# A change to a kernel

A Trainium2 kernel in raw Bass. Each change is traced through the code before it is run; then its result is given, and at the end why.

## The inputs

From the reference program:

~~~python
D_MODEL = 1024
BATCH = 1
SEQ = 512
DEPTH = 1
N_META = 16
EPS = 1e-6
ATT_HEADS = 8
ATT_HEAD_DIM = 64
ATT_WIDTH = ATT_HEADS * ATT_HEAD_DIM
Q_BLOCK = 128
HGRN_HEADS = 8
HGRN_K = 128
HGRN_V = 128
HGRN_KEY_WIDTH = HGRN_HEADS * HGRN_K
HGRN_WIDTH = HGRN_HEADS * HGRN_V
HGRN_CHUNK = 64
N_GROUPS = 4
EXPERTS_PER_GROUP = 8
N_EXPERTS = N_GROUPS * EXPERTS_PER_GROUP
TOP_K = 2
EXPERT_FF = 512
MOE_BLOCK = 128
IN_SIZES = (ATT_WIDTH, ATT_WIDTH, ATT_WIDTH, ATT_HEADS, HGRN_KEY_WIDTH, HGRN_KEY_WIDTH, HGRN_WIDTH, HGRN_WIDTH, D_MODEL, D_MODEL)
IN_WIDTH = sum(IN_SIZES)
D_FF = 2816
FOURIER_GROUPS = 8
FOURIER_GROUP_DIM = 64
D_FOURIER = FOURIER_GROUPS * FOURIER_GROUP_DIM
D_SCONV = 512
SCONV_WIDTH = 3
DN_HEADS = 4
DN_HEAD_DIM = 128
D_DN = DN_HEADS * DN_HEAD_DIM
DN_CONV_WIDTH = 3
CHUNK = 64
N_BRANCH = 3
PROJ_SIZES = (D_FOURIER, 3 * D_SCONV, 3 * D_DN, D_DN, 2 * DN_HEADS, 2 * DN_HEADS, N_BRANCH * D_MODEL)
_drawn_inputs = setup_inputs
def setup_inputs(seed=0):
    out = dict(first_inputs(seed))
    for name, value in second_inputs(seed + 1).items():
        if name != "x":
            out[name + "_2"] = value
    return out
def setup_inputs(seed=0):
    import zlib
    import numpy as np
    out = dict(_drawn_inputs(seed))
    spreads = {}
    factors = {'hgrn_norm_w': 3.416, 'b_router_group': 6.093, 'b_router_expert': 4.662, 'dn_norm_2': 3.91}
    for name, (base, spread) in spreads.items():
        noise = np.random.default_rng([zlib.crc32(name.encode()), seed]).standard_normal(out[name].shape)
        drawn = base * np.exp(spread * noise) if base else spread * noise
        out[name] = jnp.asarray(drawn.astype(out[name].dtype))
    for name, factor in factors.items():
        out[name] = (out[name] * factor).astype(out[name].dtype)
    return out
~~~

## The kernel

This version passes the check below. Parts that the changes do not touch are left out, as marked.

~~~python
from contextlib import ExitStack
import numpy as np
import concourse.bass as bass
from concourse import mybir
F32 = mybir.dt.float32
F32R = mybir.dt.float32r
I32 = mybir.dt.int32
U32 = mybir.dt.uint32
ALU = mybir.AluOpType
ACT = mybir.ActivationFunctionType
AX = mybir.AxisListType.X
MUL, ADD, SUB, MAX = ALU.mult, ALU.add, ALU.subtract, ALU.max
D, NM, S, L = 1024, 16, 512, 528
HF = 264
FF, NE, EFF = 2816, 32, 512
CAP = 64
NOV = 16
NBLK = NE + NOV
# ... lines 19 to 33 left out
    at, n = {}, 0
    for name, w in widths.items():
        at[name] = n
        n += w
    return at, n
VEC, NVEC = offsets(VECW)
CON, NCON = offsets(CONW)
# ... lines 41 to 83 left out
    def __init__(self, sem, base, engine):
        self.sem, self.base, self.n, self.engine = sem, base, 0, engine
    def next(self):
        self.n += 1
        return self.sem
    def landing(self):
        self.n += 16
        return self.sem
    def at(self, n):
        return self.sem, self.base + n
    def last(self):
        return self.sem, self.base + self.n
class Signals:
    def __init__(self, nc):
        self.nc, self.idle, self.open, self.count = nc, {}, [], 0
    def take(self, engine, name):
# ... lines 100 to 102 left out
        else:
            self.count += 1
            sem, base = self.nc.alloc_semaphore(f"{engine}_{name}{self.count}"), 0
# ... lines 106 to 108 left out
    def pe(self, name):
        return self.take("pe", name)
    def dve(self, name):
        return self.take("dve", name)
    def act(self, name):
        return self.take("act", name)
# ... lines 115 to 120 left out
    def close(self, kept=()):
        for s in self.open:
            if s not in kept:
                self.idle[s.engine].append((s.sem, s.base + s.n))
        self.open = list(kept)
# ... lines 126 to 128 left out
        self.P, self.V, self.A, self.G, self.SP = nc.tensor, nc.vector, nc.scalar, nc.gpsimd, nc.sync
        self.sig = Signals(nc)
        self.ps = nc.alloc_psum_tensor("ps", [128, 8, 512], F32).ap()
# ... lines 132 to 135 left out
        self.places, self.loads, self.idle_landed = [], 0, []
        self.lend(*self.both("ring", [128, NSLOT, SLOT]))
        sb = self.sb
        con, vec = sb("con", [128, NCON]), sb("vec", [128, NVEC])
        self.con_all, self.vec_all = con, vec
        self.con = {n: con[:, CON[n]:CON[n] + w] for n, w in CONW.items()}
        self.vec = {n: vec[:, VEC[n]:VEC[n] + w] for n, w in VECW.items()}
        self.ident = self.con["id"]
        self.wf, self.wr = sb("wf", [128, 8, 8]), sb("wr", [128, 8, 36])
        self.hT = sb("hT", [128, 8, L])
        self.uT, self.ul = self.both("uT", [128, 8, L])
        self.sq, self.rb = sb("sq", [128, 2, L]), sb("rb", [128, L])
        self.fin, self.eps2 = sb("fing", [128, 2, 8]), sb("eps2", [128, 1])
        self.ones, self.eps, self.warm = sb("o1", [128, 128]), sb("eps", [128, 1]), sb("warm", [128, 1])
        self.vrow = nc.dram_tensor("vrow", [S, D], F32, kind="Internal").ap()
    def sb(self, name, shape, dt=F32):
        return self.nc.alloc_sbuf_tensor(name, shape, dt).ap()
    def both(self, name, shape, st=None):
        at = -(-self.nc.sbuf_base // 32) * 32
        x = st.enter_context(self.nc.sbuf_tensor(name, shape, F32)).ap() if st else self.sb(name, shape)
        return x, self.nc.alloc_sbuf_tensor_at(name + "r", shape, F32R, offset=at).ap()
    def at(self, name, shape, offset, dt=F32):
        return self.nc.alloc_sbuf_tensor_at(name, shape, dt, offset=offset).ap()
    def high(self, st, name):
        self.uh = st.enter_context(self.nc.sbuf_tensor(name, [128, 8, L], F32R)).ap()
    def mm(self, out, lhsT, rhs, start, stop):
        return self.P.matmul(out, lhsT, rhs, start=start, stop=stop, skip_group_check=True)
    def tr(self, out, in_):
        n = in_.shape[0]
        return self.P.transpose(out, in_, self.ident[:n, :n])
# ... lines 166 to 176 left out
    def give(self, banks, *values):
        for b in banks:
            self.until[b] = values
    def pair(self, n=3):
        b = 2 * (self.turn % n)
        self.turn += 1
        self.take(b, b + 1)
        return b
# ... lines 185 to 245 left out
    ins = []
# ... lines 247 to 259 left out
class Norm:
    def __init__(self, k, r0, gathered=False):
        self.k, self.r0, self.n = k, r0, L - r0
        self.gathered = k.sig.dve("gathered") if gathered else None
        sig = k.sig
        self.square, self.sumsq, self.log, self.root = sig.act("square"), sig.pe("sumsq"), sig.act("log"), sig.act("root")
        self.scaled = sig.dve("scaled")
        self.sigs = [self.square, self.sumsq, self.log, self.root, self.scaled] + ([self.gathered] if gathered else [])
# ... lines 268 to 305 left out
        rb = k.rb[:, 0:n]
# ... lines 307 to 312 left out
        k.A.activation(rb, rb, ACT.Exp, scale=-0.5).then_inc(self.root.next(), 1)
    def scale_dve(self, x, w, out, m, *values):
        k = self.k
        after(k.V, *values)
        if m == 0:
            k.V.wait_ge(*self.root.at(1))
        k.V.scalar_tensor_tensor(out=out[:, m, self.r0:L], in0=x[:, m, self.r0:L], scalar=w[m],
                                 in1=k.rb[:, 0:self.n], op0=MUL, op1=MUL).then_inc(self.scaled.next(), 1)
# ... lines 321 to 326 left out
class Entry:
    def __init__(self, k, r0, gains, y, hi, lo, ahead):
        self.k, self.r0, self.n, self.gains, self.W = k, r0, L - r0, gains, ahead
        self.y, self.hi, self.lo = y, hi, lo
        sig = k.sig
        self.parts = Parts(k, "e")
        self.square, self.log, self.root = sig.act("square"), sig.act("log"), sig.act("root")
        self.gathered, self.sumsq = sig.dve("gathered"), sig.pe("sumsq")
        self.sigs = [self.parts.high, self.parts.low, self.square, self.gathered, self.sumsq, self.log, self.root]
# ... lines 336 to 342 left out
        k.V.scalar_tensor_tensor(out=self.lo[:, m, c], in0=k.hT[:, m, c], scalar=self.gains[m],
                                 in1=self.hi[:, m, c].bitcast(F32), op0=MUL, op1=SUB).then_inc(self.parts.low.next(), 1)
# ... lines 345 to 364 left out
    def root_act(self):
        k, n = self.k, self.n
        rb = k.rb[:, 0:n]
        k.table(ACT.Ln)
        k.A.wait_ge(*self.sumsq.at(1))
        k.A.activation(two(rb) if n > 512 else rb, k.wide(6) if n > 512 else k.ps[:, 7, 0:n], ACT.Ln, bias=k.eps[:, 0:1],
                       scale=1.0 / D).then_inc(self.log.next(), 1)
        k.A.wait_ge(*self.log.at(1))
        k.A.activation(rb, rb, ACT.Exp, scale=-0.5).then_inc(self.root.next(), 1)
class Split:
    def __init__(self, k, name):
        self.k, self.place, self.size, self.before = k, [], [], {}
        self.cast, self.rest, self.used = k.sig.act("cast" + name), k.sig.dve("rest" + name), k.sig.pe("used" + name)
        self.sigs = [self.cast, self.rest, self.used]
# ... lines 379 to 403 left out
        self.before[i] = j
# ... lines 405 to 411 left out
class Parts:
    def __init__(self, k, name):
        self.k, self.high, self.low = k, k.sig.act("high" + name), k.sig.dve("low" + name)
# ... lines 415 to 418 left out
        V, h = self.k.V, h.bitcast(F32)
# ... lines 420 to 426 left out
    k.ld_wf, k.ld_wr = k.sig.dma("wf"), k.sig.dma("wr")
# ... lines 428 to 438 left out
class FirstNorm:
    def __init__(self, k):
        self.k, self.n = k, Norm(k, 0)
        self.parts = Parts(k, "u1")
    def act(self, W):
        k = self.k
        for m in range(8):
            self.n.square_act(k.hT, m, k.ld_h[m // 2].last())
        W.cast_act(0)
        W.cast_act(1)
        self.n.root_act()
        for m in range(8):
            self.n.high_act(self.parts, m)
    def pe(self):
        for m in range(8):
            self.n.sum_pe(m)
    def dve(self, read, W):
        k = self.k
        W.rest_dve(0)
        W.rest_dve(1)
        for m in range(10):
            if m < 8:
                self.n.scale_dve(k.hT, [k.vec["mix"][:, i:i + 1] for i in range(8)], k.uT, m, k.ld_h[m // 2].last())
            if m >= 2:
                self.n.low_dve(self.parts, m - 2, read.at(m - 1))
class Attention:
    TODO = [(p, j, q) for p in range(4) for j in range(2) for q in range(4)]
    def __init__(self, k, st, norm, parts, oaT):
        self.ahead = None
        self.k, self.norm, self.parts, self.oaT = k, norm, parts, oaT
        sb = lambda name, shape: st.enter_context(k.nc.sbuf_tensor(name, shape, F32)).ap()
# ... lines 470 to 472 left out
        self.prob, self.probT = sb("P", [128, 3, L]), sb("PT", [128, 3, 5, 128])
        self.sm = sb("sm", [128, 3, 4])
        sig = k.sig
# ... lines 476 to 483 left out
        self.sigs = [self.value, self.o_out, self.turn_dve]
        self.W = Split(k, "a")
        k.lend(*k.both("amore", [128, 3, SLOT], st))
        self.bank = {}
# ... lines 488 to 494 left out
        k, P = self.k, self.k.P
# ... lines 496 to 514 left out
        k, W = self.k, self.W
# ... lines 516 to 529 left out
        P = k.P
# ... lines 531 to 538 left out
        k, P = self.k, self.k.P
# ... lines 540 to 553 left out
        k, P = self.k, self.k.P
# ... lines 555 to 562 left out
        k, P = self.k, self.k.P
# ... lines 564 to 577 left out
        k, A = self.k, self.k.A
# ... lines 579 to 584 left out
        A.activation(f1, f1, ACT.Exp, scale=-1.0).then_inc(g.next(), 1)
        A.wait_ge(*g.last())
        A.activation(f1, f1, ACT.Ln, bias=1.0).then_inc(g.next(), 1)
# ... lines 588 to 611 left out
        k, A, i = self.k, self.k.A, p % 2
        W = self.W
# ... lines 614 to 628 left out
        k, V = self.k, self.k.V
# ... lines 630 to 669 left out
        k, V, i = self.k, self.k.V, p % 2
# ... lines 671 to 677 left out
        k, G = self.k, self.k.G
# ... lines 679 to 683 left out
class Branch:
    def __init__(self, k, st, oaT):
        self.k, self.oaT = k, oaT
        self.gt = st.enter_context(k.nc.sbuf_tensor("gt", [128, 2, S], F32)).ap()
        sig = k.sig
        self.prod = sig.pe("bprod")
        self.sigm, self.mixed = sig.act("bsigm"), sig.dve("bmixed")
        self.part, self.chunk, self.bank = {}, {}, {}
    def load(self, W, m):
        k = self.k
        self.W = W
# ... lines 695 to 698 left out
        k, P = self.k, self.k.P
# ... lines 700 to 718 left out
    def act(self, m):
        k, A, i = self.k, self.k.A, self.part[m]
        self.W.ahead_act(i)
        for _ in range(7):
            yield 1
        k.table(ACT.Tanh)
        A.wait_ge(*self.W.used.at(i + 1))
        A.activation(self.gt[:, m % 2, :], k.ps[:, self.bank["gate", m], :], ACT.Tanh,
                     scale=0.5).then_inc(self.sigm.next(), 1)
        for _ in range(4):
            yield 1
    def dve(self, m):
        k, V = self.k, self.k.V
        self.W.ahead_dve(self.part[m])
        for _ in range(11):
            yield 1
        V.wait_ge(*self.sigm.at(m + 1))
        V.wait_ge(*self.prod.at(m + 1))
        if m == 0:
            V.wait_ge(*k.spilled.last())
        V.scalar_tensor_tensor(out=k.hT[:, m, NM:L], in0=self.gt[:, m % 2, :], scalar=1.0,
                               in1=k.ps[:, self.bank["prod", m], :], op0=ADD, op1=MUL).then_inc(self.mixed.next(), 1)
class Fill:
    def __init__(self):
        self.rest = []
# ... lines 744 to 752 left out
class Hgrn:
    def __init__(self, k, st, oh, branch, W, part, ahead):
        self.k, self.oh, self.branch, self.ahead = k, oh, branch, ahead
        sb = lambda name, shape: st.enter_context(k.nc.sbuf_tensor(name, shape, F32)).ap()
# ... lines 757 to 764 left out
        sig = k.sig
# ... lines 766 to 770 left out
        self.d_exp, self.kdt_out, self.o_sq, self.root = (sig.act(n) for n in ("hdexp", "hkdt", "hosq", "hroot"))
# ... lines 772 to 777 left out
        self.sigs = [self.fin, branch.mixed, branch.sigm, self.root]
        self.W, self.part = W, part
        self.bank = {}
        self.np = self.nr = 0
    def pair(self):
        b = 2 * (self.np % 2)
        self.np += 1
        self.k.take(b, b + 1)
        return b
    def row(self):
        b = 4 + self.nr % 2
        self.nr += 1
        self.k.take(b)
        return b
# ... lines 792 to 799 left out
        G = self.k.G
        G.memset(self.Kl, 0.0).then_inc(self.zero.next(), 1)
        G.memset(self.sc, 0.0).then_inc(self.zero.next(), 1)
    def pe(self):
        fill = Fill()
        for h in range(10):
            fill.rest += ([self.project_pe(h)] if h < 8 else []) + [self.branch.pe(m, self.pair) for m in BESIDE[h]]
            for n in range(8 if h else 0):
                if h < 9:
                    self.level_pe(h - 1, n)
                fill(STEPS[h][0])
                if h >= 2:
                    self.output_pe(h - 2, n)
                fill(STEPS[h][1])
            fill(1000)
    def product_pe(self, n, h, r0, free):
        k, W = self.k, self.W
        wh, wl = W.halves_pe(self.part[n, h])
        self.bank[n, h] = b = self.pair()
# ... lines 819 to 828 left out
        k, P = self.k, self.k.P
# ... lines 830 to 841 left out
        k, P, i = self.k, self.k.P, h % 2
# ... lines 843 to 867 left out
        k, P, i, i3 = self.k, self.k.P, h % 2, h % 3
# ... lines 869 to 893 left out
        A, lbv = self.k.A, self.lbv
# ... lines 895 to 922 left out
        k, A, i, i3 = self.k, self.k.A, h % 2, h % 3
# ... lines 924 to 949 left out
        A, i = self.k.A, h % 2
# ... lines 951 to 963 left out
        k, A, i = self.k, self.k.A, h % 2
# ... lines 965 to 968 left out
        k, A, i = self.k, self.k.A, h % 2
# ... lines 970 to 1040 left out
    def level_dve(self, h, n):
# ... lines 1042 to 1044 left out
        if n < 7:
            nb = S // (2 * hs)
            blocks = lambda x: x.rearrange("p (n x) -> p n x", n=nb)
            B, d3 = blocks(bb[:, NM:L]), blocks(self.dd[:, n % 2, :])
# ... lines 1049 to 1083 left out
        nb = 64 // hs
# ... lines 1085 to 1092 left out
    def output_dve(self, h, n):
# ... lines 1094 to 1106 left out
        if n == 7:
            rb = k.rb[:, 0:S]
            V.wait_ge(*self.root.at(h + 1))
            V.scalar_tensor_tensor(out=rb, in0=self.g[:, i3, :], scalar=1.0, in1=rb, op0=ADD, op1=MUL).then_inc(
                self.gn.next(), 1)
            V.wait_ge(*self.gn.last())
# ... lines 1113 to 1125 stand in the diff
    def product_pe(self, i, xh, xl, r0, first, free):
        k = self.k
# ... lines 1128 to 1130 left out
        k.give((b, b + 1), free)
    def pe(self):
        k = self.k
        for m in range(8):
            self.product_pe(2 * m, k.uh, k.ul, NM, None, self.sigm.at(m + 1))
# ... lines 1136 to 1142 stand in the diff
            W.ahead_act(2 * m)
            k.table(ACT.Tanh)
# ... lines 1145 to 1147 left out
            A.activation(self.gt[:, m % 2, :], k.ps[:, self.bank[2 * m], :], ACT.Tanh, scale=0.5).then_inc(
                self.sigm.next(), 1)
            if m == 0:
                for x in range(8):
                    self.po.high_act(self.oh[:, x, :], self.oH[:, x, :])
            W.ahead_act(2 * m + 1)
        for m in range(8):
            self.pm.high_act(k.hT[:, m, NM:L], k.uh[:, m, NM:L], self.mixed.at(m + 1), W.used.at(16), scale=0.5)
        for m in range(8):
# ... lines 1157 to 1163 stand in the diff
            i = m % 2
            W.ahead_dve(2 * m)
            if m == 0:
                for x in range(8):
                    self.po.low_dve(self.oh[:, x, :], self.oH[:, x, :], self.oL[:, x, :], x)
# ... lines 1169 to 1175 left out
            V.tensor_tensor(k.hT[:, m, NM:L], self.gt[:, i, :], k.hT[:, m, NM:L], ADD).then_inc(self.mixed.next(), 1)
# ... lines 1177 to 1194 left out
def block1(k):
    loads = [k.ld_vec, k.ld_con, k.ld_wf, k.ld_wr]
    with ExitStack() as st:
        k.high(st, "buh")
        oaT = st.enter_context(k.nc.sbuf_tensor("oaT", [128, 4, S], F32)).ap()
        with ExitStack() as st2:
# ... lines 1201 to 1210 left out
            att.act()
            att.dve()
# ... lines 1213 to 1218 stand in the diff
            W2 = Split(k, "m1")
            rec = Hgrn(k, st2, oh, branch, W, part, W2)
            k.spill1 = k.nc.dram_tensor("hspill1", [128, 8, L], F32, kind="Internal").ap()
            k.spilled = k.sig.pdma("spilled")
            k.G.dma_start(k.spill1, k.hT).then_inc(k.spilled.landing(), 16)
            rec.pool()
            rec.sp()
            for w, n in (("w_oh", 8), ("w_o", 4)):
                for m in range(n):
                    for x in range(2):
                        W2.load(k.a[w][m, :, 1024 * x:1024 * x + 1024])
            rec.pe()
            rec.act()
            rec.dve()
# ... lines 1233 to 1251 stand in the diff
        self.nb, self.io = sb("rnb", [128, 3, 32]), sb("rio", [128, 64])
# ... lines 1253 to 1266 stand in the diff
        self.gated, self.indexed, self.blocks = (sig.dve(n) for n in ("gated", "indexed", "blocks"))
        self.spread, self.given = sig.dve("spread"), sig.dve("given")
        self.rows = [sig.pdma(f"rows{i}") for i in range(4)]
# ... lines 1270 to 1289 stand in the diff
        self.bank["rank"] = b = k.pair()
        flat = lambda x: x.rearrange("p a e -> p (a e)")
        k.mm(k.ps[:, b, 0:128], k.con["u"], flat(self.e2), True, False)
        P.wait_ge(*self.summed.at(4))
        k.mm(k.ps[:, b, 32:128], k.ones, flat(self.pre[:, 0:3, :]), False, True)
        ins = k.mm(k.ps[:, b + 1, 0:32], k.ones, self.pre[:, 3, :], True, True)
        ins.then_inc(self.rank.next(), 1)
        k.give((b, b + 1), self.ranked.at(1))
        P.wait_ge(*self.placed.at(1))
# ... lines 1299 to 1305 left out
        P.wait_ge(*self.spread.at(1))
        for h in range(2):
            for j in range(8):
                ins = k.mm(k.ps[64 * h:64 * h + 64, b + 1, 0:NBLK], self.R[:, j, :], self.G[:, j, :], j == 0, j == 7)
        ins.then_inc(self.pick.next(), 1)
        k.give((b, b + 1), self.given.at(3))
    def row_pe(self, i):
        k = self.k
# ... lines 1314 to 1332 stand in the diff
        A.wait_ge(*self.gdiff.at(1))
        A.activation(gd, gd, ACT.Exp).then_inc(self.gexp.next(), 1)
# ... lines 1335 to 1338 left out
        A.activation(v2, v2, ACT.Exp).then_inc(self.vexp.next(), 1)
        self.row_act(3)
    def pool(self):
        k, G = self.k, self.k.G
# ... lines 1343 to 1349 stand in the diff
        V.tensor_tensor(eq, eq, w, MUL).then_inc(s.next(), 1)
        V.wait_ge(*s.last())
        V.tensor_reduce(m, eq, AX, MAX).then_inc(s.next(), 1)
# ... lines 1353 to 1372 stand in the diff
        up = lambda x, n: x.unsqueeze(2).to_broadcast([128, 4, n])
        row = lambda x, n: x[:, 0:n].unsqueeze(1).to_broadcast([128, 4, n])
        g1, gx, gd = (self.g4[:, j, :].rearrange("p (a c) -> p a c", a=4) for j in range(3))
        V.wait_ge(*self.biased.at(1))
        V.tensor_reduce(gm, gl, AX, MAX).then_inc(s.next(), 1)
        V.wait_ge(*s.last())
        V.tensor_tensor(gd, gl, up(gm, 4), SUB).then_inc(self.gdiff.next(), 1)
        V.tensor_tensor(gx, gl, up(gm, 4), ALU.is_equal).then_inc(s.next(), 1)
        self.first_dve(g1, gx, row(down, 4))
        V.wait_ge(*self.gexp.at(1))
        V.tensor_reduce(gsum, gd, AX, ADD).then_inc(s.next(), 1)
# ... lines 1384 to 1401 left out
        V.tensor_tensor(e2, ee, up(v2, 32), ALU.is_equal).then_inc(s.next(), 1)
        self.first_dve(oh[:, 1], e2, row(down, 32))
        V.tensor_tensor(v2, v2, v1, SUB).then_inc(self.vdiff.next(), 1)
        V.wait_ge(*self.vexp.at(1))
# ... lines 1406 to 1409 left out
        V.tensor_tensor(self.gate[:, 0, :], v1, pg, MUL).then_inc(self.gated.next(), 1)
        V.wait_ge(*self.gated.last())
        V.tensor_tensor(self.gate[:, 1, :], v2, self.gate[:, 0, :], MUL).then_inc(self.gated.next(), 1)
        V.wait_ge(*s.last())
        V.tensor_tensor(e2, oh[:, 0], oh[:, 1], ADD).then_inc(self.both.next(), 1)
        V.wait_ge(*self.both.at(1))
        V.tensor_copy(self.pre[:, 0, :], e2[:, 0, :]).then_inc(self.summed.next(), 1)
# ... lines 1417 to 1483 stand in the diff
        V.tensor_copy(self.tokens, k.ps[0:64, b, 0:NBLK]).then_inc(self.given.next(), 1)
        V.wait_ge(*self.pick.at(2))
        V.tensor_copy(self.pair, k.ps[:, b + 1, NBLK:NBLK + NE // 2]).then_inc(self.given.next(), 1)
        V.tensor_copy(self.gates, k.ps[:, b + 1, 0:NBLK]).then_inc(self.given.next(), 1)
        self.nxt.meta_dve()
        V.tensor_tensor(self.cmp, end[0:1].unsqueeze(1).to_broadcast([1, NOV, 32]),
                        iota[0:1, 0:NOV].unsqueeze(2).to_broadcast([1, NOV, 32]), ALU.is_le).then_inc(s.next(), 1)
        V.wait_ge(*s.last())
        V.tensor_reduce(self.ovf, self.cmp, AX, ADD).then_inc(s.next(), 1)
        V.wait_ge(*s.last())
        V.tensor_scalar(self.ov[:, 1:1 + NOV], self.ovf, NE - 1.0, None, ALU.min).then_inc(self.blocks.next(), 1)
        V.tensor_copy(self.ov[:, 0:1], end[0:1, 31:32]).then_inc(self.blocks.next(), 1)
class Experts:
    def __init__(self, k, st, route, more, free, nxt, ahead):
        self.nxt, self.ahead = nxt, ahead
        self.k, self.route, self.xg, self.idx = k, route, route.xg, route.idx
# ... lines 1500 to 1507 stand in the diff
        self.chunk0 = k.loads
# ... lines 1509 to 1687 left out
class Overflow:
    def __init__(self, k, st, route):
# ... lines 1690 to 1695 left out
        sem = lambda n: Sig(k.nc.alloc_semaphore("over_" + n), 0, n)
# ... lines 1697 to 1767 left out
    def act(self):
        k, A = self.k, self.k.A
        A.wait_ge(*self.into.at(4))
        A.activation(self.hb[:, 0, :], k.ps[0:64, 1, :], ACT.Silu).then_inc(self.silu.next(), 1)
# ... lines 1772 to 1793 left out
class BlockEnd:
    def __init__(self, k):
# ... lines 1796 to 1854 left out
    def dve(self, exp, W):
# ... lines 1856 to 1869 left out
        for m in range(8):
            sq, w = self.squares[:, m, :], k.fin[:, 0, m:m + 1]
# ... lines 1872 to 1883 left out
    def pe(self, exp):
        self.exp = exp
        for m in range(6):
            exp.to_pe(4 * NE - 8 + m)
# ... lines 1888 to 1910 left out
    def mean_pe(self):
# ... lines 1912 to 1914 left out
        k.mm(k.ps[:, b, :], k.ones, self.squares[:, 0, :], True, True).then_inc(self.mean.next(), 1)
        k.give((b, b + 1), self.rlog.at(1))
    def late_act(self):
# ... lines 1918 to 1920 left out
        k.A.activation(r, k.ps[:, self.bank, :], ACT.Ln, bias=k.eps[:, 0:1], scale=1.0 / D).then_inc(self.rlog.next(), 1)
        k.A.wait_ge(*self.rlog.at(1))
        k.A.activation(r, r, ACT.Exp, scale=-0.5).then_inc(self.rroot.next(), 1)
    def late_dve(self, m):
        k, h = self.k, self.k.hT[:, m, NM:L]
# ... lines 1926 to 1936 stand in the diff
        route.dve()
        route.pool()
        with ExitStack() as st2:
            exp = Experts(k, st2, route, 10, free, end, W)
# ... lines 1941 to 1944 left out
            for eng in (k.P, k.V, k.A, k.G, k.SP):
                eng.wait_ge(*route.blocks.last())
# ... lines 1947 to 1963 left out
class Ffn:
    NT = [8, 8, 6]
    def __init__(self, k, st, name, r0, norm, W, w_fi, w_fo, gain1, nxt, free):
# ... lines 1967 to 1989 left out
    def row(self, x):
        return two(x) if self.r0 == 0 else x
# ... lines 1992 to 2003 left out
    def give(self, b, value):
        self.k.give((b, b + 1) if self.r0 == 0 else (b,), value)
# ... lines 2006 to 2161 left out
def ffn(k, name, r0, norm, W, g1, nxt, kept, free, ahead=None):
# ... lines 2163 to 2184 left out
class Decays:
    def __init__(self, k, st):
# ... lines 2187 to 2269 left out
class ConvFourier:
    def __init__(self, k, st, norm, gains, sc, fo, dec):
# ... lines 2272 to 2463 left out
class Gates:
    def __init__(self, k, st, sc, fo):
        self.k, self.sc, self.fo = k, sc, fo
        self.gt = st.enter_context(k.nc.sbuf_tensor("mgt", [128, 2, S], F32)).ap()
        self.gd = k.nc.dram_tensor("gspill", [128, 8, S], F32, kind="Internal").ap()
        sig = k.sig
        self.prod, self.sigm, self.sent = sig.pe("gprod"), sig.act("gsigm"), sig.pdma("gsent")
        self.f_out, self.s_mul, self.s_out = sig.dve("gf"), sig.dve("gsmul"), sig.dve("gs")
        self.part, self.chunk, self.bank = {}, {}, {}
# ... lines 2473 to 2502 left out
    def pe(self, m, pair):
        k, c = self.k, self.chunk[m]
        yield from self.gate_pe("f", m, pair, self.sigm.at(3 * m + 1))
        yield from self.gate_pe("s", m, pair, self.sigm.at(3 * m + 2))
        w = k.chunk(c)
        k.P.wait_ge(*k.there(c))
        yield from self.out_pe("F", m, tiles(kt(w[:, 0:512], 4), 4), self.fo, 0, pair, self.f_out.at(m + 1))
        yield from self.out_pe("S", m, tiles(kt(w[:, 512:1024], 4), 4), self.sc, NM, pair, self.s_mul.at(m + 1))
        yield from self.gate_pe("d", m, pair, self.sigm.at(3 * m + 3))
    def act(self, m):
        k, A, W, gt = self.k, self.k.A, self.W, self.gt
# ... lines 2514 to 2534 left out
    def dve(self, m):
        k, V, W, gt = self.k, self.k.V, self.W, self.gt
# ... lines 2537 to 2572 left out
class DeltaNet:
    def __init__(self, k, st, dn, dec, gates):
# ... lines 2575 to 2631 left out
    def pair(self):
        self.nb += self.nb % 2
        b = self.nb % 4
        self.nb += 2
        self.k.take(b, b + 1)
        return b
# ... lines 2638 to 2651 left out
    def at(self, x, d, n):
        return x[:, d, C2 * n:C2 * n + C2]
    def row(self, b):
        return self.k.ps[0:C2, b:b + 2, 0:HF]
# ... lines 2656 to 3134 left out
    def step_dve(self, h, step, d, fill):
# ... lines 3136 to 3146 left out
        S = self.Sd[:, d, :]
# ... lines 3148 to 3190 left out
class MixerEnd:
    def __init__(self, k, st, dn, gates, net, gains, nxt):
# ... lines 3193 to 3314 left out
def mixer(k, norm, nxt, kept):
    with ExitStack() as st:
# ... lines 3317 to 3319 left out
        with ExitStack() as st2:
            con = ConvFourier(k, st2, norm, gain(k, 2), sc, fo, dec)
# ... lines 3322 to 3340 left out
        end = MixerEnd(k, st, dn, gates, net, gain(k, 3), nxt)
        end.first_pool(net)
        free = [s.last() for s in net.sigs + [gates.sent, k.spilled]]
# ... lines 3344 to 3358 left out
def layout(i):
# ... lines 3360 to 3365 left out
    vec = np.zeros((128, NVEC), np.float32)
# ... lines 3367 to 3424 left out
    return {n: np.ascontiguousarray(v) for n, v in o.items()}
def program(nc, a, out):
# ... lines 3427 to 3435 stand in the diff
        ffn(k, "1", 0, norm, W, 1, mixed, kept, free, lambda: ConvFourier.load(k, conv))
        second = lambda: Entry(k, NM, gain(k, 4), k.at("mgb", [128, 8, L], 147424), k.uh,
                               k.at("ful2", [128, 8, L], 116928, F32R), Split(k, "f2"))
        last, free = mixer(k, mixed, second, kept)
# ... lines 3440 to 3454 left out
~~~

## The check

Each version is built for the chip and then run in the instruction-level simulator with its race detector on. The run must end, and the outputs must be finite and agree with the reference within bounds. A version can fail by a data race, a semaphore race, a deadlock, NaN or inf, wrong values, a read of memory that it has not written, or a refusal by the build. The simulator fills memory that was never written with NaN and refuses most reads of bytes that still belong to an earlier tile.

## Change 1, to the kernel above

~~~diff
--- before.py
+++ after.py
@@ -1113,13 +1113,14 @@
             V.scalar_tensor_tensor(out=self.oh[:, h, :], in0=self.oo[:, i, :], scalar=self.hn, in1=rb, op0=MUL,
                                    op1=MUL).then_inc(self.fin.next(), 1)
 class MixOut:
-    def __init__(self, k, st, oh, gt, nrm, W):
-        self.k, self.oh, self.gt, self.nrm, self.W = k, oh, gt, nrm, W
+    def __init__(self, k, st, oh, oh_at, gt, nrm, W):
+        self.k, self.oh, self.oh_at, self.gt, self.nrm, self.W = k, oh, oh_at, gt, nrm, W
         sb = lambda n: st.enter_context(k.nc.sbuf_tensor(n, [128, 8, S], F32R)).ap()
         self.oH, self.oL = sb("moh"), sb("mol")
         self.po, self.pm = Parts(k, "mo"), Parts(k, "mm")
         sig = k.sig
         self.sigm, self.gated, self.mixed, self.h_out = sig.act("msigm"), sig.dve("mgated"), sig.dve("mmixed"), sig.dve("mh")
+        self.gained, self.logits, self.lg_out = sig.act("gained"), sig.pe("logits"), sig.dve("lgT")
         self.back = sig.pdma("hback")
         self.sigs = [self.h_out, self.nrm.square, self.W.used]
         self.bank = {}
@@ -1136,7 +1137,25 @@
             self.product_pe(2 * m + 1, self.oH, self.oL, 0, None if m else self.po.low, self.gated.at(m + 1))
         for m in range(8):
             self.product_pe(16 + m, k.uh, k.ul, NM, None if m else self.pm.low, self.h_out.at(m + 1))
+        k.P.wait_ge(*k.ld_wr.last())
+        self.lg_bank = b = k.pair()
+        for m in range(0, 4, 2):
+            self.logits_pe(m)
         self.nrm.gathered_pe()
+        for m in range(4, 8, 2):
+            self.logits_pe(m)
+        k.give((b, b + 1), self.lg_out.at(2))
+    def logits_pe(self, m):
+        k, b = self.k, self.lg_bank
+        for h in range(2):
+            k.P.wait_ge(*self.gained.at(m + h + 1))
+            k.mm(k.ps[64 * h:64 * h + 36, b, :], k.wr[:, m + h, :], self.oh[:, m + h, :], m == 0, m == 6).then_inc(
+                self.logits.next(), 1)
+    def gain_act(self, m):
+        k = self.k
+        k.A.wait_ge(*self.h_out.at(m + 1))
+        k.A.activation(self.oh[:, m, :], k.hT[:, m, NM:L], ACT.Copy, scale=k.vec["ffn"][:, m:m + 1]).then_inc(
+            self.gained.next(), 1)
     def act(self):
         k, A, W = self.k, self.k.A, self.W
         for m in range(8):
@@ -1157,7 +1176,9 @@
             W.ahead_act(16 + m)
             if m:
                 self.nrm.square_act(k.hT, m - 1, self.h_out.at(m))
+                self.gain_act(m - 1)
         self.nrm.square_act(k.hT, 7, self.h_out.at(8))
+        self.gain_act(7)
     def dve(self):
         k, V, W = self.k, self.k.V, self.W
         for m in range(8):
@@ -1213,6 +1234,7 @@
             att.pool()
             k.join(*att.sigs, *k.ld_h, k.ld_con)
             k.sig.close(loads + W.sigs)
+        oh_at = k.nc.sbuf_base
         oh = st.enter_context(k.nc.sbuf_tensor("oh", [128, 8, S], F32)).ap()
         with ExitStack() as st2:
             branch = Branch(k, st, oaT)
@@ -1233,19 +1255,18 @@
             k.join(*rec.sigs, k.spilled)
             k.sig.close(loads + W2.sigs)
         norm = Norm(k, NM, True)
-        mix = MixOut(k, st, oh, branch.gt, norm, W2)
+        mix = MixOut(k, st, oh, oh_at, branch.gt, norm, W2)
         mix.pe()
         mix.act()
         mix.dve()
         mix.pool()
         k.join(*mix.sigs)
-        k.sig.close(loads + norm.sigs)
-    return norm, [s.last() for s in mix.sigs]
+        k.sig.close(loads + norm.sigs + [mix.gained, mix.logits, mix.lg_out])
+    return mix, [s.last() for s in mix.sigs]
 class Route:
-    def __init__(self, k, st, norm, nxt):
-        self.k, self.norm, self.nxt = k, norm, nxt
+    def __init__(self, k, st, mix, nxt):
+        self.k, self.mix, self.norm, self.nxt = k, mix, mix.nrm, nxt
         sb = lambda name, shape, dt=F32: st.enter_context(k.nc.sbuf_tensor(name, shape, dt)).ap()
-        self.xg = sb("xg", [128, 4, D])
         self.lg, self.oh = sb("lg", [128, 4, 36]), sb("roh", [128, 2, 4, 32])
         self.ee, self.e2, self.pre = sb("ree", [128, 4, 32]), sb("re2", [128, 4, 32]), sb("rpre", [128, 4, 32])
         self.g4, self.s = sb("rg4", [128, 3, 16]), sb("rs", [128, 16, 8])
@@ -1253,14 +1274,21 @@
         self.gate = sb("gate", [128, 2, 4])
         self.R, self.B, self.G = sb("rR", [128, 8, 64]), sb("rB", [128, 8, NBLK]), sb("rG", [128, 8, NBLK])
         self.tokens, self.pair, self.gates = sb("rtok", [64, NBLK]), sb("rpair", [128, NE // 2]), sb("rgates", [128, NBLK])
-        self.row = sb("rrow", [128, S])
+        self.row, self.rt = sb("rrow", [128, S]), sb("rroot", [128, 4])
         self.idx, self.ov = sb("idx", [64, NBLK], U32), k.at("ov", [1, 1 + NOV], 229280, I32)
-        self.cmp, self.ovf = sb("rcmp", [1, NOV, 32]), sb("rovf", [1, NOV])
-        self.lgT, self.to = sb("lgT", [36, S]), sb("eto", [128, 2, S], F32R)
+        self.ovf = sb("rovf", [1, NOV])
+        self.lgT, self.ac = sb("lgT", [36, S]), sb("eact", [128, 2, 512])
+        self.lgT2 = k.sq[0:36, 0, 0:S]
+        self.cmp = self.lgT[0:1, 0:32 * NOV].rearrange("p (n e) -> p n e", n=NOV)
+        self.xT, self.hT = sb("exT", [128, 2, 8, 64]), sb("ehT", [128, 2, 4, 64])
+        sb("rpad", [128, (mix.oh_at - k.nc.sbuf_base) // 4])
+        self.raw, self.xg = mix.oh, sb("xg", [128, 4, D])
+        self.sent = k.uT.rearrange("p a c -> p (a c)")[:, 0:4 * D].rearrange("p (i d) -> p i d", i=4)
         sig = k.sig
-        self.logits, self.lturn, self.rturn = sig.pe("logits"), sig.pe("lturn"), sig.pe("rturn")
+        self.lturn, self.rturn, self.tturn = sig.pe("lturn"), sig.pe("rturn"), sig.pe("rootturn")
         self.rank, self.pick = sig.pe("rank"), sig.pe("pick")
-        self.lg_out, self.gexp, self.vexp, self.rowed = (sig.act(n) for n in ("lgT", "gexp", "vexp", "row"))
+        self.lg_out, self.rooted = mix.lg_out, sig.act("rooted")
+        self.gexp, self.vexp, self.rowed = (sig.act(n) for n in ("gexp", "vexp", "row"))
         self.biased, self.gdiff, self.vdiff, self.both = (sig.dve(n) for n in ("biased", "gdiff", "vdiff", "both"))
         self.summed = sig.dve("rsummed")
         self.step, self.ranked, self.placed = sig.dve("step"), sig.dve("ranked"), sig.dve("placed")
@@ -1270,20 +1298,18 @@
         self.bank = {}
     def pe(self):
         k, P = self.k, self.k.P
-        P.wait_ge(*k.ld_wr.last())
-        self.bank["logits"] = b = k.pair()
-        for m in range(8):
-            P.wait_ge(*self.norm.scaled.at(m + 1))
-            ins = k.mm(k.ps[0:36, b, :], k.wr[:, m, :], k.uT[:, m, NM:L], m == 0, m == 7)
-        ins.then_inc(self.logits.next(), 1)
-        k.give((b, b + 1), self.lg_out.at(1))
         self.row_pe(0)
-        P.wait_ge(*self.lg_out.at(1))
         self.bank["lturn"] = b = k.pair()
+        P.wait_ge(*self.norm.root.at(1))
         for i in range(4):
-            ins = k.tr(k.ps[:, b, 36 * i:36 * i + 36], self.lgT[:, 128 * i:128 * i + 128])
+            ins = k.mm(k.ps[:, b + 1, i:i + 1], k.rb[0:1, 128 * i:128 * i + 128], k.ones[0:1, 0:1], True, True)
+        ins.then_inc(self.tturn.next(), 1)
+        P.wait_ge(*self.lg_out.at(2))
+        for i in range(4):
+            for h, lgT in enumerate((self.lgT, self.lgT2)):
+                ins = k.mm(k.ps[:, b, 36 * i:36 * i + 36], lgT[:, 128 * i:128 * i + 128], k.ident[0:36, 0:36], h == 0, h == 1)
         ins.then_inc(self.lturn.next(), 1)
-        k.give((b, b + 1), self.biased.at(1))
+        k.give((b, b + 1), self.biased.at(1), self.rooted.at(1))
         for i in range(1, 4):
             self.row_pe(i)
         P.wait_ge(*self.both.at(1))
@@ -1314,19 +1340,21 @@
         self.bank["row", i] = b = k.pair()
         for x in range(8):
             ins = k.tr(k.ps[:, b + x // 4, 128 * (x % 4):128 * (x % 4) + 128],
-                       k.uT[:, x, NM + 128 * i:NM + 128 * i + 128])
+                       self.raw[:, x, 128 * i:128 * i + 128])
         ins.then_inc(self.rturn.next(), 1)
         k.give((b, b + 1), self.rowed.at(2 * i + 2))
     def row_act(self, i):
         A, ps, b = self.k.A, self.k.ps, self.bank["row", i]
         A.wait_ge(*self.rturn.at(i + 1))
-        A.copy(self.xg[:, i, 0:512], ps[:, b, :]).then_inc(self.rowed.next(), 1)
-        A.copy(self.xg[:, i, 512:1024], ps[:, b + 1, :]).then_inc(self.rowed.next(), 1)
+        for j in range(2):
+            A.activation(self.sent[:, i, 512 * j:512 * j + 512], ps[:, b + j, :], ACT.Copy, scale=self.rt[:, i:i + 1]).then_inc(
+                self.rowed.next(), 1)
     def act(self):
         k, A = self.k, self.k.A
         self.norm.root_act()
-        A.wait_ge(*self.logits.at(1))
-        A.copy(self.lgT, k.ps[0:36, self.bank["logits"], :]).then_inc(self.lg_out.next(), 1)
+        A.wait_ge(*self.tturn.at(1))
+        A.copy(self.rt, k.ps[:, self.bank["lturn"] + 1, 0:4]).then_inc(self.rooted.next(), 1)
+        A.wait_ge(*self.rooted.at(1))
         self.row_act(0)
         gd = self.g4[:, 2, :]
         k.table(ACT.Exp)
@@ -1343,7 +1371,7 @@
         G.dma_start(k.hT[:, :, 0:NM], k.a["m2T"]).then_inc(k.ld_m2.landing(), 16)
         for i in range(4):
             G.wait_ge(*self.rowed.at(2 * i + 2))
-            G.dma_start(k.vrow[128 * i:128 * i + 128, :], self.xg[:, i, :]).then_inc(self.rows[i].landing(), 16)
+            G.dma_start(k.vrow[128 * i:128 * i + 128, :], self.sent[:, i, :]).then_inc(self.rows[i].landing(), 16)
     def first_dve(self, out, eq, w):
         V, s, m = self.k.V, self.step, self.s[:, 3, 0:4]
         V.wait_ge(*s.last())
@@ -1353,20 +1381,23 @@
         V.wait_ge(*s.last())
         V.tensor_tensor(out, eq, m.unsqueeze(2).to_broadcast(list(eq.shape)), ALU.is_equal).then_inc(s.next(), 1)
     def dve(self):
-        k, V = self.k, self.k.V
-        for m in range(8):
-            self.norm.scale_dve(k.hT, [k.vec["ffn"][:, i:i + 1] for i in range(8)], k.uT, m)
+        k, V, mix, iota = self.k, self.k.V, self.mix, self.k.con["io"]
+        for j in range(8):
+            V.tensor_scalar(self.row[:, 64 * j:64 * j + 64], iota, 64.0 * j, None, ADD)
+        V.tensor_scalar(self.io, iota, -1.0, 64.0, MUL, ADD).then_inc(self.step.next(), 1)
+        V.wait_ge(*self.norm.root.at(1))
+        for h, lgT in enumerate((self.lgT, self.lgT2)):
+            V.wait_ge(*mix.logits.at(7 + h))
+            p = slice(64 * h, 64 * h + 36)
+            V.tensor_tensor(lgT, k.ps[p, mix.lg_bank, :], k.rb[p, 0:S], MUL).then_inc(self.lg_out.next(), 1)
         self.choose_dve()
         self.place_dve()
     def choose_dve(self):
         k, V, s = self.k, self.k.V, self.step
         lg, oh, ee, e2, down, iota = self.lg, self.oh, self.ee, self.e2, self.io, k.con["io"]
-        for j in range(8):
-            V.tensor_scalar(self.row[:, 64 * j:64 * j + 64], iota, 64.0 * j, None, ADD)
         V.wait_ge(*self.lturn.at(1))
         V.tensor_tensor(lg, k.ps[:, self.bank["lturn"], 0:144].rearrange("p (a c) -> p a c", a=4),
                         k.vec["rb"].unsqueeze(1).to_broadcast([128, 4, 36]), ADD).then_inc(self.biased.next(), 1)
-        V.tensor_scalar(down, iota, -1.0, 64.0, MUL, ADD).then_inc(s.next(), 1)
         gl = lg[:, :, 0:4]
         gm, gsum, pg = (self.s[:, j, 0:4] for j in range(3))
         v1, v2 = self.s[:, 4, 0:4], self.s[:, 5, 0:4]
@@ -1417,67 +1448,66 @@
         for i in range(1, 4):
             V.wait_ge(*self.summed.last())
             V.tensor_tensor(self.pre[:, i, :], self.pre[:, i - 1, :], e2[:, i, :], ADD).then_inc(self.summed.next(), 1)
+        self.expert_dve()
+    def expert_dve(self):
+        k, V, s = self.k, self.k.V, self.step
+        prod = k.sq[:, 1, 0:256].rearrange("p (j e) -> p j e", j=8)
+        V.tensor_tensor(prod, self.oh.rearrange("p k a e -> p (k a) e"),
+                        k.con["io"][:, 0:32].unsqueeze(1).to_broadcast([128, 8, 32]), MUL).then_inc(s.next(), 1)
+        V.wait_ge(*s.last())
+        V.tensor_reduce(self.s[:, 7, :], prod, AX, ADD).then_inc(s.next(), 1)
     def place_dve(self):
         k, V, s = self.k, self.k.V, self.step
-        oh, ee, iota, b = self.oh, self.ee, k.con["io"], self.bank["rank"]
-        row = lambda x, n: x[:, 0:n].unsqueeze(1).to_broadcast([128, 4, n])
-        rank = k.ps[:, b, 0:128].rearrange("p (a e) -> p a e", a=4)
-        half = lambda j: self.s[:, j, :].rearrange("p (k a) -> p k a", k=2)
+        oh, iota, b = self.oh, k.con["io"], self.bank["rank"]
         f = lambda j: self.s[:, j, :]
-        rk, eid, obk = (half(j) for j in (6, 7, 8))
-        cnt, nob, end = (self.nb[:, j, :] for j in range(3))
+        nob, end = self.nb[:, 1, :], self.nb[:, 2, :]
+        edge = self.row[:, 64:512:64]
+        prod = k.sq[:, 0, 0:256].rearrange("p (k a e) -> p k a e", k=2, a=4)
+        over = k.sq[:, 0, 256:480].rearrange("p (e n) -> p e n", n=7)
+        past = k.sq[:, 1, 256:312].rearrange("p (j n) -> p j n", n=7)
+        here = k.sq[:, 1, 0:384].rearrange("p (k a n) -> p k a n", k=2, a=4)
+        four = lambda x: x.rearrange("p (k a) n -> p k a n", k=2)
         V.wait_ge(*self.rank.at(1))
-        V.tensor_copy(cnt, k.ps[:, b + 1, 0:32]).then_inc(s.next(), 1)
-        for c in range(2):
-            V.wait_ge(*s.last())
-            V.tensor_tensor(ee, oh[:, c], rank, MUL).then_inc(self.ranked.next() if c else s.next(), 1)
-            V.wait_ge(*(self.ranked if c else s).last())
-            V.tensor_reduce(rk[:, c, :], ee, AX, ADD).then_inc(s.next(), 1)
+        V.tensor_tensor(over, k.ps[:, b + 1, 0:32].unsqueeze(2).to_broadcast([128, 32, 7]),
+                        edge.unsqueeze(1).to_broadcast([128, 32, 7]), ALU.is_gt).then_inc(s.next(), 1)
+        V.tensor_tensor(prod, oh, k.ps[:, b, 0:128].rearrange("p (a e) -> p a e", a=4).unsqueeze(1).to_broadcast(
+            [128, 2, 4, 32]), MUL).then_inc(self.ranked.next(), 1)
         V.wait_ge(*s.last())
-        V.tensor_scalar(nob, cnt, 64.0, None, ALU.is_gt).then_inc(s.next(), 1)
-        for n in range(2, 8):
-            V.wait_ge(*s.last())
-            V.scalar_tensor_tensor(out=nob, in0=cnt, scalar=64.0 * n, in1=nob, op0=ALU.is_gt, op1=ADD).then_inc(
-                s.next(), 1)
+        V.tensor_reduce(nob, over, AX, ADD).then_inc(s.next(), 1)
+        V.wait_ge(*self.ranked.last())
+        V.tensor_reduce(f(6), prod.rearrange("p k a e -> p (k a) e"), AX, ADD).then_inc(s.next(), 1)
         V.wait_ge(*s.last())
         V.tensor_tensor_scan(end, k.ones[:, 0:32], nob, 0.0, MUL, ADD).then_inc(s.next(), 1)
+        V.tensor_tensor(past, f(6).unsqueeze(2).to_broadcast([128, 8, 7]),
+                        edge.unsqueeze(1).to_broadcast([128, 8, 7]), ALU.is_ge).then_inc(s.next(), 1)
         V.wait_ge(*s.last())
         V.tensor_tensor(nob, end, nob, SUB).then_inc(s.next(), 1)
-        for c in range(2):
-            for out, by in ((obk, nob), (eid, iota)):
-                V.wait_ge(*s.last())
-                V.tensor_tensor(ee, oh[:, c], row(by, 32), MUL).then_inc(s.next(), 1)
-                V.wait_ge(*s.last())
-                V.tensor_reduce(out[:, c, :], ee, AX, ADD).then_inc(s.next(), 1)
+        V.tensor_reduce(f(9), past, AX, ADD).then_inc(s.next(), 1)
         V.wait_ge(*s.last())
-        V.tensor_scalar(f(9), f(6), 64.0, None, ALU.is_ge).then_inc(s.next(), 1)
-        for n in range(2, 8):
-            V.wait_ge(*s.last())
-            V.scalar_tensor_tensor(out=f(9), in0=f(6), scalar=64.0 * n, in1=f(9), op0=ALU.is_ge, op1=ADD).then_inc(
-                s.next(), 1)
+        V.tensor_tensor(prod.rearrange("p k a e -> p (k a) e"), oh.rearrange("p k a e -> p (k a) e"),
+                        nob.unsqueeze(1).to_broadcast([128, 8, 32]), MUL).then_inc(s.next(), 1)
+        V.scalar_tensor_tensor(out=f(6), in0=f(9), scalar=-64.0, in1=f(6), op0=MUL, op1=ADD).then_inc(s.next(), 1)
         V.wait_ge(*s.last())
-        V.scalar_tensor_tensor(out=f(6), in0=f(9), scalar=-64.0, in1=f(6), op0=MUL, op1=ADD).then_inc(s.next(), 1)
+        V.tensor_reduce(f(8), prod.rearrange("p k a e -> p (k a) e"), AX, ADD).then_inc(s.next(), 1)
+        V.tensor_tensor(self.R, iota.unsqueeze(1).to_broadcast([128, 8, 64]), f(6).unsqueeze(2).to_broadcast([128, 8, 64]),
+                        ALU.is_equal)
         V.wait_ge(*s.last())
         V.tensor_tensor(f(11), f(9), f(8), ADD).then_inc(s.next(), 1)
         V.wait_ge(*s.last())
         V.scalar_tensor_tensor(out=f(11), in0=f(11), scalar=NE - 1.0, in1=f(7), op0=ADD, op1=SUB).then_inc(s.next(), 1)
         V.wait_ge(*s.last())
-        V.tensor_scalar(f(10), f(9), 1.0, None, ALU.min).then_inc(s.next(), 1)
-        V.wait_ge(*s.last())
-        V.tensor_tensor(f(10), f(10), f(11), MUL).then_inc(s.next(), 1)
+        V.scalar_tensor_tensor(out=f(10), in0=f(9), scalar=1.0, in1=f(11), op0=ALU.min, op1=MUL).then_inc(s.next(), 1)
         V.wait_ge(*s.last())
         V.tensor_tensor(f(10), f(10), f(7), ADD).then_inc(s.next(), 1)
         V.wait_ge(*s.last())
-        for j in range(8):
-            V.tensor_scalar(self.R[:, j, :], iota, f(6)[:, j:j + 1], None, ALU.is_equal)
-            ins = V.tensor_scalar(self.B[:, j, :], iota[:, 0:NBLK], f(10)[:, j:j + 1],
-                                  k.con["tok"][:, j % 4:j % 4 + 1], ALU.is_equal, MUL)
-        ins.then_inc(self.placed.next(), 1)
+        V.tensor_tensor(here.rearrange("p k a n -> p (k a) n"), iota[:, 0:NBLK].unsqueeze(1).to_broadcast([128, 8, NBLK]),
+                        f(10).unsqueeze(2).to_broadcast([128, 8, NBLK]), ALU.is_equal).then_inc(s.next(), 1)
+        V.wait_ge(*s.last())
+        V.tensor_tensor(four(self.B), here, k.con["tok"].unsqueeze(1).unsqueeze(3).to_broadcast([128, 2, 4, NBLK]),
+                        MUL).then_inc(self.placed.next(), 1)
         V.wait_ge(*self.gated.at(2))
-        for j in range(8):
-            ins = V.tensor_scalar(self.G[:, j, :], iota[:, 0:NBLK], f(10)[:, j:j + 1], self.gate[:, j // 4, j % 4:j % 4 + 1],
-                                  ALU.is_equal, MUL)
-        ins.then_inc(self.spread.next(), 1)
+        V.tensor_tensor(four(self.G), here, self.gate.unsqueeze(3).to_broadcast([128, 2, 4, NBLK]), MUL).then_inc(
+            self.spread.next(), 1)
         b = self.bank["pick"]
         V.wait_ge(*self.pick.at(1))
         V.tensor_copy(self.idx, k.ps[0:64, b, 0:NBLK]).then_inc(self.indexed.next(), 1)
@@ -1500,8 +1530,8 @@
         sb = lambda name, shape, dt=F32: st.enter_context(k.nc.sbuf_tensor(name, shape, dt)).ap()
         self.more = more
         k.lend(*k.both("rmore", [128, more, SLOT], st), *free)
-        self.xT, self.hT = sb("exT", [128, 2, 8, 64]), sb("ehT", [128, 2, 4, 64])
-        self.ac, self.to = sb("eact", [128, 2, 512]), route.to
+        self.xT, self.hT, self.ac = route.xT, route.hT, route.ac
+        self.to = sb("eto", [128, 2, S], F32R)
         y, r = (x.rearrange("p a c -> p (a c)") for x in (k.uT, k.ul))
         part = lambda x, j: x[:, 1024 * j:1024 * j + 1024]
         self.yb, self.yl, self.yh = [part(y, j) for j in (0, 1)], [part(r, j) for j in (0, 1)], [part(r, j) for j in (2, 3)]
@@ -1926,11 +1956,11 @@
         k.V.wait_ge(*self.rroot.at(1))
         k.V.scalar_tensor_tensor(out=h, in0=h, scalar=k.vec["fin"][:, m:m + 1], in1=k.sq[:, 0, 0:S], op0=MUL,
                                  op1=MUL).then_inc(self.scale_h.next(), 1)
-def experts(k, norm, free, kept):
+def experts(k, mix, free, kept):
     W = Split(k, "f1")
     end = BlockEnd(k)
     with ExitStack() as st:
-        route = Route(k, st, norm, end)
+        route = Route(k, st, mix, end)
         end.constants_dve()
         route.pe()
         route.act()
@@ -3427,9 +3457,9 @@
     k = K(nc, a, out)
     setup(k)
     kept = [k.ld_vec, k.ld_con, k.ld_wf, k.ld_wr]
-    norm, free = block1(k)
+    mix, free = block1(k)
     with ExitStack() as k.st:
-        norm, W, free = experts(k, norm, free, kept)
+        norm, W, free = experts(k, mix, free, kept)
         conv = Split(k, "c")
         mixed = Entry(k, 0, gain(k, 2), k.uT, k.at("cuh", [128, 8, L], 195552, F32R), k.at("cul", [128, 8, L], 212448, F32R),
                       conv)
~~~

### Trace

1. The diff, hunk by hunk.
- `MixOut` takes `oh_at` and gains signals `gained`, `logits`, `lg_out`.
- `MixOut.pe` takes a pair `lg_bank` and runs 8 router matmuls on `oh` around `gathered_pe`. `gain_act` overwrites `oh` with `hT*ffn`.
- `block1` records `oh_at`, keeps the new signals and returns `mix`.
- `Route.__init__`: `xg` moves behind `rpad`. `rt`, `lgT2` (in `sq`), `cmp` (in `lgT`), `raw` and `sent` (in `uT`) appear, and `exT`, `ehT`, `eact` move in.
- `Route.pe/act/pool`: the logits go, root columns are turned, and rows are turned from `raw` and scaled by `rt`.
- `Route.dve`: the 8 `scale_dve` calls go, and logits are scaled by `rb`. `expert_dve` and `place_dve` are batched with scratch in `sq`.
- `Experts` takes tiles from the route and allocates `eto`. `program` passes `mix`.

2. Does `xg` land on `oh`? Before `oh`, block 1 holds `buh` 8·528·4 = 16896 and `oaT` 8192, together 25088 bytes. Route tiles: lg 576, roh 1024, ree/re2/rpre 1536, rg4 192, rs 512, rnb 384, rio 256, gate 32, giving 4512. Then rR 2048, rB and rG 3072, rtok 192, rpair 64, rgates 192, rrow 2048, rroot 16 (32 padded), idx 192, rovf 64, giving 12416. Then lgT 2048, eact 4096, exT 4096, ehT 2048, giving 24704. The pad is 384 bytes, positive, so `xg` (16384 bytes) covers `oh` (16384 bytes) exactly, provided `BlockEnd` allocates nothing on the stack; its body is left out.

3. Do early Route writes hit live data? They fall on `buh` and `oaT`. `uh` is read by products 16..23, and `h_out.at(8)` follows those. `k.join(*mix.sigs)` includes `h_out`. Logits matmuls may still be running after the join, but they read only `oh` and `wr`, and no Route tile except `xg` lies on `oh`. `rmore` begins after `xg`, on `gt`/`moh`/`mol`, whose readers finished before `h_out`.

4. Is `oh` still needed when `gain_act(m)` writes it? `po.low_dve` reads it on DVE, long before `h_out`, and `po.high_act` reads it earlier on ACT. `k.A.wait_ge(*self.h_out.at(m + 1))` follows both. For m=0 it waits 1, for m=7 it waits 8. `vec["ffn"]` is ordered through DVE, which has used loaded vectors before `h_out`.

5. Logits. m = 0,2,4,6 with h = 0,1 waits for gained 1..8. Outputs are partitions 0:36 and 64:100 in one bank, with `start` at m==0 for each. The Trainium skill's PSUM page gives a zero region of bank × written quadrants: {0,1} and {2,3}. The two groups do not clear each other. `logits` reaches 7 with the last h=0 matmul and 8 with the last h=1 one.

6. DVE waits for `logits.at(7)` and reads quadrants 0,1 while matmul 8 may write quadrants 2,3 of the same bank. Is that a collision? The same PSUM page measures different quadrants of one bank as clean. The h=1 read waits for 8. If the detector compared whole banks this would be flagged; that remains a small risk.

7. Operands of that instruction: PSUM partition 64 and `rb` partition 64, output at partition 0, 36 lanes. There is one PSUM input and the start partitions are aligned. `lgT2` in `sq` overwrites the squares after `root.at(1)`, which follows `sumsq`.

8. PE order: logits, `row_pe(0)`, wait root, four K=1 matmuls into bank b+1 columns 0..3, wait `lg_out.at(2)`, then pairs of matmuls with `h == 0` start and `h == 1` stop. Each 36-column group closes before the next `start` clears bits. A deadlock? ACT does `root_act` (needs `sumsq`, issued in mix), then waits `tturn`, which needs only root and row 0. DVE needs root and logits. No cycle appears. `row_pe(1)` reuses the `lg_bank` pair after `lg_out.at(2)`, which PE has already waited for. ACT reads bank b+1 while PE writes bank b.

9. Rows. `raw` is complete since PE waited for gained 8. `sent` is 4096 of `uT`'s 4224 floats. `uT` shares its bytes with `ul`, last read by products 16..23, so that is closed by the join. Later `yb`/`yl` writes need expert results, hence gathers from `vrow`. The gather waits are left out, but `rows[i]` existed for that data and its landing also ends the read of `sent`. `rt[:, i]` is the root per token, so `h*gain*root` is the old value. The gather's write to `xg` comes after the rows landed, after `rturn`, after the last read of `raw`.

10. `expert_dve` fills `s[:,7,:]` in (k a) order, matching the old `half` layout. It uses `sq[:,1,0:256]`, disjoint from `lgT2` in `sq[:,0]`. `oh` was awaited before `both`.

11. `place_dve`: `edge` is columns 64..448 step 64, seven values equal to 64n, matching the old n=1..7. `over` is 32·7 = 224 (256:480), `past` is 56, `here` is 8·48 = 384. `over` reads bank b+1 with only `s`, while the pair is given on `ranked.at(1)` of the next instruction. The PSUM page calls the VectorE queue strict FIFO, and that signal is attached to the later engine instruction, so `over` is covered.

12. Reuse: `prod` is rewritten after the wait covering the reduce into `f(6)`. `f(6)` is changed after the wait covering `past`. `here` overwrites `past` after `f(9)` was awaited. `R` lacks an increment but precedes `placed` on DVE. `f(10)` = min(f9,1)·f11 equals the old pair. `B` and `G` use three free dimensions, which fits the three 3-D patterns. `G` waits `gated.at(2)`.

13. `down` is now incremented on `step` first; `gm` makes it 2 and the next wait covers both. `cmp` needs 16·32 = 512 floats of row 0 of `lgT`, whose PE readers ended before `biased`. Whether left-out code (Overflow) still names `route.to` is not visible.

14. Space: `cmp`'s 2048 bytes go, and 32+384 are added, so the total shrinks.

15. No fault follows from the printed lines. The riskiest access is the DVE read of the logits bank beside matmul 8, closed by the quadrant split and `mix.logits.at(7 + h)`. Next is the reuse of `oh` as `xg`, closed by `rpad` and the rows' landing. A pass is forecast.

Verdict before the run: it passes the check (chance of passing: 77 in 100).

### Result

The version passed the check. It also gave the right result on a Trainium2 chip.

## Why change 1 passed

A near version failed with a data race:

~~~text
RaceCondition: Single-core race (core 0)
WRITE(uT) without proper synchronization with prior op READ(uTr_50) which is PE instruction #3078, but this WRITE is only synchronized with PE instructions through #3076.
Prior Instruction I-6110 :  PE Matmult out=[dt.float32@ps_set+2048:[[4096, 128], [1, 512]]] in=[dt.float32r@uTr_50_set+16:[[4224, 128], [1, 512]], dt.float32r@ringr_49_set+7168:[[8192, 128], [1, 128]]] start_tensor_calc=False stop_tensor_calc=False tile_size=(128, 128) tile_position=(0, 0) 
[cut]
~~~

From that version to this one (the hunks that bear on the fault; 8 others are left out):

~~~diff
--- before.py
+++ after.py
@@ -1150,10 +1150,10 @@
         for h in range(2):
             k.P.wait_ge(*self.gained.at(m + h + 1))
-            k.mm(k.ps[64 * h:64 * h + 36, b, :], k.wr[:, m + h, :], k.uT[:, m + h, NM:L], m == 0, m == 6).then_inc(
+            k.mm(k.ps[64 * h:64 * h + 36, b, :], k.wr[:, m + h, :], self.oh[:, m + h, :], m == 0, m == 6).then_inc(
                 self.logits.next(), 1)
     def gain_act(self, m):
         k = self.k
         k.A.wait_ge(*self.h_out.at(m + 1))
-        k.A.activation(k.uT[:, m, NM:L], k.hT[:, m, NM:L], ACT.Copy, scale=k.vec["ffn"][:, m:m + 1]).then_inc(
+        k.A.activation(self.oh[:, m, :], k.hT[:, m, NM:L], ACT.Copy, scale=k.vec["ffn"][:, m:m + 1]).then_inc(
             self.gained.next(), 1)
     def act(self):
@@ -1277,6 +1277,12 @@
         self.row, self.rt = sb("rrow", [128, S]), sb("rroot", [128, 4])
         self.idx, self.ov = sb("idx", [64, NBLK], U32), k.at("ov", [1, 1 + NOV], 229280, I32)
-        self.cmp, self.ovf = sb("rcmp", [1, NOV, 32]), sb("rovf", [1, NOV])
-        self.lgT, self.to = sb("lgT", [100, S]), sb("eto", [128, 2, S], F32R)
+        self.ovf = sb("rovf", [1, NOV])
+        self.lgT, self.ac = sb("lgT", [36, S]), sb("eact", [128, 2, 512])
+        self.lgT2 = k.sq[0:36, 0, 0:S]
+        self.cmp = self.lgT[0:1, 0:32 * NOV].rearrange("p (n e) -> p n e", n=NOV)
+        self.xT, self.hT = sb("exT", [128, 2, 8, 64]), sb("ehT", [128, 2, 4, 64])
+        sb("rpad", [128, (mix.oh_at - k.nc.sbuf_base) // 4])
+        self.raw, self.xg = mix.oh, sb("xg", [128, 4, D])
+        self.sent = k.uT.rearrange("p a c -> p (a c)")[:, 0:4 * D].rearrange("p (i d) -> p i d", i=4)
         sig = k.sig
         self.lturn, self.rturn, self.tturn = sig.pe("lturn"), sig.pe("rturn"), sig.pe("rootturn")
@@ -1336,5 +1341,5 @@
         for x in range(8):
             ins = k.tr(k.ps[:, b + x // 4, 128 * (x % 4):128 * (x % 4) + 128],
-                       k.uT[:, x, NM + 128 * i:NM + 128 * i + 128])
+                       self.raw[:, x, 128 * i:128 * i + 128])
         ins.then_inc(self.rturn.next(), 1)
         k.give((b, b + 1), self.rowed.at(2 * i + 2))
@@ -1343,5 +1348,5 @@
         A.wait_ge(*self.rturn.at(i + 1))
         for j in range(2):
-            A.activation(self.xg[:, i, 512 * j:512 * j + 512], ps[:, b + j, :], ACT.Copy, scale=self.rt[:, i:i + 1]).then_inc(
+            A.activation(self.sent[:, i, 512 * j:512 * j + 512], ps[:, b + j, :], ACT.Copy, scale=self.rt[:, i:i + 1]).then_inc(
                 self.rowed.next(), 1)
     def act(self):
~~~

The easiest place to break is the early write of the gained rows. `gain_act(m)` waits only for `self.h_out.at(m + 1)`, so only product 16+m is known to be done. The later products, up to 23, still read every chunk of `k.uh` and `k.ul`, and `ul` shares its bytes with `uT`.

The near version wrote `k.uT[:, m, NM:L]` there. Its message shows a float32r matmul, #3078, reading `uTr_50_set+16`, which is chunk 0 from column NM. The `uT` write was ordered only through #3076. Likely this is `gain_act(0)` against product 17.

The passing version writes `self.oh[:, m, :]`. No product reads `oh`: the odd products up to 15 take `self.oH` and `self.oL`, and the casts that read `oh` come before `h_out`. The logits and `row_pe` then read `oh`.

`uT` is written later, as `sent`. `row_act` waits for `rturn`, and PE reaches those transposes after waiting for all eight `gained` counts, each after its `h_out`. So product 23 is done.

The rule comes from code and message: a wait for one product's result does not cover the next product's reads.

The trace in hindsight. The forecast was right. Step 4 decided it, by listing the casts that read `oh` before `gain_act` writes it; step 9 closed the later `sent` write into `uT`. Recounted: 25088 − 24704 = 384 bytes of pad, `xg` and `oh` 16384 each, seven edges 64 to 448, `over` 224, `here` 384.

The result settles for the checker the doubt of step 6, matmul 8 beside the read of its bank, and the `over` read given away on `ranked` in step 11. Step 2 rested on the unseen `BlockEnd` body, step 8 on `gathered_pe` taking no pair, step 9 on unseen gather waits, step 13 on unseen uses of `route.to`. Step 15 ranked the quadrant split first, although the nearer danger was where `gain_act` writes.

To carry over. When an elementwise write moves up into a loop of matmul products, check that its wait covers the last product reading those bytes under any alias, not just the product whose result it uses.
